# A change to a kernel

A Trainium2 kernel in raw Bass. Each change is traced through the code before it is run; then its result is given, and at the end why.

## The inputs

From the reference program:

~~~python
D_MODEL = 1024
BATCH = 1
SEQ = 512
DEPTH = 1
DEC_BATCH = 8
DEC_SEQ = 16
PAST_LEN = 256
CHUNK = 64
EPS = 1e-6
ROPE_BASE = 10000.0
RET_HEADS = 8
RET_DK = 64
RET_DV = 64
MLA_HEADS = 8
MLA_NOPE = 64
MLA_ROPE = 32
MLA_V = 64
MLA_Q_RANK = 256
MLA_KV_RANK = 256
Q_BLOCK = 128
RET_QK_W = RET_HEADS * RET_DK
RET_V_W = RET_HEADS * RET_DV
MLA_OUT_W = MLA_HEADS * MLA_V
MIX_W = RET_V_W + MLA_OUT_W
IN_COLS = 2 * RET_QK_W + 2 * RET_V_W + MLA_Q_RANK + MLA_KV_RANK + MLA_ROPE
PEER_HEADS = 8
PEER_N_KEYS = 128
PEER_N_EXPERTS = PEER_N_KEYS * PEER_N_KEYS
PEER_DK = 256
PEER_TOPK = 16
PEER_BLOCK = 256
kernel_name = 'hybrid_retention_mla_peer_stream'
_drawn_inputs = setup_inputs
def setup_inputs(seed: int = 0) -> dict:
    key = jax.random.key(seed)
    ks = jax.random.split(key, 20)
    f32 = jnp.float32
    def nrm(k, shape, scale):
        return jax.random.normal(k, shape, f32) * scale
    def gain(k, shape):
        return 1.0 + 0.02 * jax.random.normal(k, shape, f32)
    return {
        'x_prompt': nrm(ks[0], (BATCH, SEQ, D_MODEL), 1.0),
        'x_sample': nrm(ks[1], (DEC_BATCH, DEC_SEQ, D_MODEL), 1.0),
        'cache_mla_ckv': nrm(ks[2], (DEPTH, DEC_BATCH, PAST_LEN, MLA_KV_RANK), 1.0),
        'cache_mla_krope': nrm(ks[3], (DEPTH, DEC_BATCH, PAST_LEN, MLA_ROPE), 1.0),
        'state_retention': nrm(ks[4], (DEPTH, DEC_BATCH, RET_HEADS, RET_DK, RET_DV), 0.5),
        'ln1_w': gain(ks[5], (DEPTH, D_MODEL)),
        'w_in': nrm(ks[6], (DEPTH, D_MODEL, IN_COLS), D_MODEL ** -0.5),
        'ret_gn_w': gain(ks[7], (DEPTH, RET_V_W)),
        'mla_q_norm_w': gain(ks[8], (DEPTH, MLA_Q_RANK)),
        'mla_w_uq': nrm(ks[9], (DEPTH, MLA_Q_RANK, MLA_HEADS, MLA_NOPE + MLA_ROPE), MLA_Q_RANK ** -0.5),
        'mla_kv_norm_w': gain(ks[10], (DEPTH, MLA_KV_RANK)),
        'mla_w_uk': nrm(ks[11], (DEPTH, MLA_KV_RANK, MLA_HEADS, MLA_NOPE), MLA_KV_RANK ** -0.5),
        'mla_w_uv': nrm(ks[12], (DEPTH, MLA_KV_RANK, MLA_HEADS, MLA_V), MLA_KV_RANK ** -0.5),
        'w_o': nrm(ks[13], (DEPTH, MIX_W, D_MODEL), MIX_W ** -0.5),
        'ln2_w': gain(ks[14], (DEPTH, D_MODEL)),
        'peer_w_q': nrm(ks[15], (DEPTH, D_MODEL, PEER_HEADS * PEER_DK), D_MODEL ** -0.5),
        'peer_sub_keys': nrm(ks[16], (DEPTH, PEER_HEADS, 2, PEER_N_KEYS, PEER_DK // 2), (PEER_DK // 2) ** -0.5),
        'peer_u': nrm(ks[17], (DEPTH, PEER_N_EXPERTS, D_MODEL), D_MODEL ** -0.5),
        'peer_v': nrm(ks[18], (DEPTH, PEER_N_EXPERTS, D_MODEL), PEER_HEADS ** -0.5),
        'lnf_w': gain(ks[19], (D_MODEL,)),
    }
def setup_inputs(seed=0):
    import zlib
    import numpy as np
    out = dict(_drawn_inputs(seed))
    spreads = {}
    factors = {'ret_gn_w': 13.089,
     'mla_q_norm_w': 7.588,
     'mla_kv_norm_w': 2.736,
     'lnf_w': 22.76,
     'ln2_w': 13.378}
    for name, (base, spread) in spreads.items():
        noise = np.random.default_rng([zlib.crc32(name.encode()), seed]).standard_normal(out[name].shape)
        drawn = base * np.exp(spread * noise) if base else spread * noise
        out[name] = jnp.asarray(drawn.astype(out[name].dtype))
    for name, factor in factors.items():
        out[name] = (out[name] * factor).astype(out[name].dtype)
    return out
~~~

## The kernel

This version passes the check below. Parts that the changes do not touch are left out, as marked.

~~~python
from contextlib import ExitStack
import numpy as np
import concourse.bass as bass
from concourse import mybir
F32 = mybir.dt.float32
U32 = mybir.dt.uint32
ALU = mybir.AluOpType
ACT = mybir.ActivationFunctionType
AX_X = mybir.AxisListType.X
P = 128
D_MODEL = 1024
SEQ = 512
# ... lines 13 to 17 left out
HEADS = 8
HD = 64
ROPE = 32
RANK = 256
QD = HD + ROPE
IN_COLS = 4 * HEADS * HD + 2 * RANK + ROPE
PROMPT_TILES = SEQ // P
TILES = PROMPT_TILES + 1
SAMPLE = PROMPT_TILES
KD = D_MODEL // P
KEYS = 128
TOPK = 16
EXPERTS = KEYS * KEYS
HP = 2 * HEADS
PICKS = HEADS * TOPK
PARTS = 2
PART_PICKS = PICKS // PARTS
GROUP = 32
SHARE = P // GROUP
ITEMS = P // SHARE
NGROUPS = TILES * PICKS // GROUP
# ... lines 39 to 45 stand in the diff
OFF_CQ, OFF_CKV, OFF_KPE = 2048, 2304, 2560
MASKED = -1e30
LOWEST = -3.0e38
def boundary(t):
    checks = [("keys", 2, 7), ("keys", 3, 7), ("turn_idx", 0, 2), ("pairs", 1, 3), ("best", 2, 6), ("best", 3, 6),
# ... lines 51 to 54 left out
    out = []
    for i, check in enumerate(checks):
# ... lines 57 to 66 stand in the diff
            + [("turn_c", 0, 3), ("q_rope", 0, 4), ("q_nope", 0, 6), ("q_lat", 0, 6), ("q_lat", 1, 4)]
            + [("attend", i, attend) for i in range(HEADS + 3)]
            + [("values_up", 0, 11), ("turn_mix", 0, 4)]
            + [("w_o", i, 6) for i in range(4)]
            + [("residual", 0, 5), ("norm2", 0, 4), ("turn_x2", 0, 5)]
            + [("query", i, 7) for i in range(6)] + [("query", 6, 9), ("query", 7, 9), ("query", 8, 15)] + boundary(t))
DOTS = 2
UNITS = PICKS // DOTS
# ... lines 75 to 81 stand in the diff
    if t == 0:
        return [EARLY.count((step, i)) for step, i, _ in steps_of(t)]
    shares = [share for _, _, share in steps_of(t)]
    total = ENDS[t] - ENDS[t - 1]
    upto = [round(total * sum(shares[:i]) / sum(shares)) for i in range(len(shares) + 1)]
    return [after - before for before, after in zip(upto, upto[1:])]
def unit_span(t, step):
    before = (0, *ENDS)[t] + sum(slot_units(t)[:step])
# ... lines 90 to 92 left out
def group_at(number, later):
    g, at = divmod(number - later, GROUP_UNITS)
    return g - 1 if at == 0 and 1 <= g <= NGROUPS else None
# ... lines 96 to 135 left out
def build(nc, a, out):
    g_sample = [float(np.exp(v * DEC_SEQ)) for v in log_decay()]
    ctx = ExitStack()
    with ctx:
        def sb(name, shape, dt=F32):
            return ctx.enter_context(nc.sbuf_tensor(name, shape, dt))
        def sem(name):
            return ctx.enter_context(nc.semaphore(name))
# ... lines 144 to 146 left out
        WB = 3
        wblk = sb("wblk", [P, WB, D_MODEL])
        PJ, MIX, R = 0, 3072, 4096
# ... lines 150 to 166 left out
        ident = sb("ident", [P, P])
        ln1 = sb("ln1", [P, KD])
        ln2 = sb("ln2", [P, D_MODEL])
        lnf = sb("lnf", [P, D_MODEL])
# ... lines 171 to 175 left out
        ckvt = keys_all[:, 1024:2048].rearrange("p (k n) -> p k n", k=2)
        krt = keys_all[0:ROPE, 2048:2560]
# ... lines 178 to 184 stand in the diff
        pair_idx = sb("pair_idx", [P, 2, PICKS], U32)
        dots = sb("dots", [P, 2, GROUP])
        wgt = sb("wgt", [P, SHARE, GROUP])
        ssq1 = sb("ssq1", [P, TILES])
        rstd1 = sb("rstd1", [P, TILES])
        stat = sb("stat", [P, 64])
# ... lines 191 to 200 left out
        xt_pair = three(wv(R, 2 * D_MODEL), KD)
        stage = three(wv(R + 2 * D_MODEL, 2 * 512), 2)
# ... lines 203 to 205 left out
        pj = wv(PJ, IN_COLS)
# ... lines 207 to 250 left out
        bj = three(wv(MIX + 896, 128).bitcast(U32), HEADS)
        sm = [wv(R + 6144 + PART_PICKS * i, PART_PICKS) for i in range(8)]
# ... lines 253 to 259 stand in the diff
            return F[i][0:parts, :].rearrange("p (k n) -> p k n", k=8)
        xt_in, xs_in, consts_in, small_in = (sem("xt0_in"), sem("xt_pair_in")), (sem("xs0_in"), sem("xs_in")), (sem("consts0_in"), sem("consts_in")), sem("small_in")
# ... lines 262 to 273 left out
        xt_ok, mm_in, ev_in = sem("xt_ok"), sem("mm_in"), sem("ev_in")
        xt_pair_ok, ev_pj = sem("xt_pair_ok"), sem("ev_pj")
# ... lines 276 to 287 left out
        tr_p, ev_pt, mm_pv, ev_pv = sem("tr_p"), sem("ev_pt"), sem("mm_pv"), sem("ev_pv")
# ... lines 289 to 291 left out
        ms_2, root_2, x2_ok, tr_x2, ev_x2 = sem("ms_2"), sem("root_2"), sem("x2_ok"), sem("tr_x2"), sem("ev_x2")
        ev_pq, mm_ps, ev_ps = sem("ev_pq"), sem("mm_ps"), sem("ev_ps")
# ... lines 294 to 306 stand in the diff
        def pieces(t):
            return [(P * j, min(P, nkeys(t) - P * j)) for j in range((nkeys(t) + P - 1) // P)]
        block = ctx.enter_context(nc.Block())
        @block.sync
        def _(sp):
# ... lines 312 to 322 left out
            sp.wait_ge(mm_in, NIN)
# ... lines 324 to 338 left out
            for t in range(TILES):
                if t == SAMPLE:
                    sp.wait_ge(state_ok, SAMPLE)
# ... lines 342 to 358 left out
                sp.dma_start(hbuf[:, t % 2, :], a["x_all"][P * t:P * t + P, :]).then_inc(xres_in, 16)
                if t - 1 in PAIRED:
                    for i in range(2):
                        sp.wait_ge(stored[i], 48 * (t // 2 + 1))
                    sp.dma_start(pj, proj_d[t // 2]).then_inc(pj_in, 16)
                if t == SAMPLE - 1:
                    sp.wait_ge(ev_s, 2 * SAMPLE)
                    sp.dma_start(dmask[:, :, :], a["d_sample"]).then_inc(dmask_in, 16)
                if t == SAMPLE:
                    sp.wait_ge(new_ckv_out, 16)
                    for b in range(DEC_BATCH + 2):
                        if b < DEC_BATCH:
                            if b >= 2:
                                sp.wait_ge(mm_sc, SAMPLE * HEADS + b - 1)
# ... lines 373 to 375 left out
                        if b >= 2:
                            c = b - 2
                            if c >= 2:
                                sp.wait_ge(mm_pv, SAMPLE * HEADS + c - 1)
# ... lines 380 to 384 left out
                for i in range(KD + HP):
# ... lines 386 to 388 left out
                    src = a["w_o"][P * i:P * i + P, :] if i < KD else a["w_q"][i - KD]
                    sp.dma_start(wblk[:, n % WB, :], src).then_inc(wblk_in[n % WB], 16)
                    if t == SAMPLE - 1 and i == KD + 4:
                        sp.wait_ge(ev_pv, SAMPLE * HEADS)
                        sp.wait_ge(outs_done, 32 * SAMPLE)
                        for h in range(ST_BUFS):
                            sp.dma_start(st_buf[h], a["state"][h]).then_inc(st_landed[h], 16)
                if t in PAIRED:
                    for b in range(IN_BLOCKS):
                        n = block_base(t) + KD + HP + b
                        sp.wait_ge(wblk_used, n - WB + 1)
                        if b < IN_BLOCKS - 1:
                            dst, src = wblk[:, n % WB, :], a["w_in"][b // 4, :, D_MODEL * (b % 4):D_MODEL * (b % 4 + 1)]
                        else:
                            dst, src = wblk[:, n % WB, 0:KD * ROPE], a["w_in_pe"]
                        sp.dma_start(dst, src).then_inc(wblk_in[n % WB], 16)
                        if b == 1:
                            sp.wait_ge(mm_ps, 4 * (t + 1))
                            sp.dma_start(xt_pair, a["x_t"][:, :, P * (t + 1):P * (t + 3)]).then_inc(xt_in[1], 16)
# ... lines 408 to 412 left out
            sp.wait_ge(outs_done, 16 * (1 + SAMPLE + TILES))
# ... lines 414 to 416 left out
        def _(pool):
            for cb, buf in loads:
                if cb in (3, 4):
                    pool.wait_ge(mm_in, cb - 2)
                src = a["w_in"][cb] if cb < 5 else a["w_in_pe"]
                pool.dma_start(win[buf].rearrange("p k n -> p (k n)"), src).then_inc(win_in[buf], 16)
            nc.gpsimd.memset(spread_w[:, :, :], 0.0).then_inc(spread_zero, 1)
            pool.wait_ge(mm_in, NIN)
            pool.wait_ge(sq_done, TILES)
            def wait_slot(place):
                if place >= SLOTS:
                    table, n = slot_user[place - SLOTS]
                    if table == "u":
                        pool.wait_ge(dot_ok, n + 1)
                    else:
                        pool.wait_ge(rows_done, n + 1)
            def gather_u(n):
# ... lines 434 to 437 left out
                nc.gpsimd.indirect_dma_start(row_slot[u_place(n) % SLOTS], None, a["u"],
                                             bass.IndirectOffsetOnAxis(eidx[:, t % 2, pick:pick + 1], 0)
                                             ).then_inc(row_in[u_place(n) % SLOTS], 16)
            def gather_v(n):
                t, item = divmod(n, PICKS)
                if item % PART_PICKS == 0:
                    pool.wait_ge(idx_ok, SHARE * (n // PART_PICKS + 1))
                wait_slot(v_place(n))
                nc.gpsimd.indirect_dma_start(row_slot[v_place(n) % SLOTS], None, a["v"],
                                             bass.IndirectOffsetOnAxis(pair_idx[:, t % 2, item:item + 1], 0)
                                             ).then_inc(row_in[v_place(n) % SLOTS], 16)
# ... lines 449 to 454 left out
        def _(pe):
            mm, tr = nc.tensor.matmul, nc.tensor.transpose
            def project_first(cb, buf):
                pe.wait_ge(win_in[buf], 16 * (1 + (cb in (3, 4))))
                pe.wait_ge(xt_ok, KD)
                if cb >= 4:
                    pe.wait_ge(ev_in, cb - 3)
# ... lines 462 to 465 left out
            for cb, buf in loads:
                project_first(cb, buf)
            pe.wait_ge(consts_in[0], 16 * 5)
            def project(t, b):
                p, cb = t // 2, b // 4
# ... lines 471 to 491 stand in the diff
                    dst = f4(g, HD)
                    for i in range(4):
                        last = tr(dst[:, i, :], qk[:, HD * (4 * g + i):HD * (4 * g + i + 1)], ident[:, :])
# ... lines 495 to 502 left out
            def ret_sums(t):
# ... lines 504 to 511 left out
                if t < SAMPLE:
                    if t >= 1:
                        pe.wait_ge(state_ok, t)
                        for h in range(HEADS):
                            last = mm(f8(3)[:, h, :], q_t[:, h, :], state[:, h, :], start=True, stop=True)
                        last.then_inc(mm_os, 1)
                    for h in range(HEADS):
                        last = mm(f8(0, HD)[:, h, :], kdec[:, HD * h:HD * h + HD], v[:, HD * h:HD * h + HD],
# ... lines 520 to 525 stand in the diff
                mm(F[h % 2][:, :], q_t[:, h, :], st_buf[h % ST_BUFS], start=True, stop=True).then_inc(mm_ss, 1)
                if h >= 1:
                    pe.wait_ge(ev_su, h)
                pe.wait_ge(vm_ok, h + 1)
                mm(F[3][0:HD, :], kdec[:, HD * h:HD * h + HD], vmask[h % 2].rearrange("p b e -> p (b e)"),
                   start=True, stop=True).then_inc(mm_su, 1)
            w4 = w_uq[:, :, :].rearrange("p k (h d) -> p k h d", h=HEADS)
            def turn_c(t):
# ... lines 534 to 538 left out
                for k in range(2):
                    tr(f4(2)[:, k, :], cqn[:, P * k:P * k + P], ident[:, :])
                    tr(f4(2)[:, 2 + k, :], kv_new[:, P * k:P * k + P], ident[:, :])
                tr(F[3][0:ROPE, 0:P], kpe, ident[:, :]).then_inc(tr_c, 1)
            def q_rope(t):
                pe.wait_ge(ev_c, t + 1)
                for k in range(2):
# ... lines 546 to 551 stand in the diff
                        last = mm(f4(1)[half, h // 2, :], w4[:, k, h, 0:HD], cq_t[:, k, :], start=(k == 0), stop=(k == 1))
                last.then_inc(mm_qn, 1)
            def q_lat(t, k):
# ... lines 555 to 593 left out
            def turn_probs(t, u):
# ... lines 595 to 598 left out
                for j, (lo, w) in enumerate(pieces(t)):
                    last = tr(F[2][0:w, P * j:P * j + P], prob[u % 2][:, lo:lo + w], ident[:, :])
                last.then_inc(tr_p, 1)
            def values(t, u):
                n = t * HEADS + u
                pe.wait_ge(ev_pt, n + 1)
                if t == SAMPLE:
# ... lines 606 to 611 stand in the diff
                            lhs = ckv[:, j, P * k:P * k + P]
                        else:
                            lhs = ca[u % 2][:, j, P * k:P * k + P] if j < 2 else ca_n[u % 2][:, P * k:P * k + P]
                        last = mm(F[3][:, P * k:P * k + P], lhs, prob_t[u % 2][0:w, P * j:P * j + P],
                                  start=(j == 0), stop=(j == len(pieces(t)) - 1))
                last.then_inc(mm_pv, 1)
            def values_up(t):
                pe.wait_ge(ev_pv, HEADS * (t + 1))
# ... lines 620 to 624 left out
            def turn_mix(t):
                pe.wait_ge(y_ok, t + 1)
                for g in range(2):
                    if g == 1:
                        pe.wait_ge(ev_mo, t + 1)
                    for i in range(4):
                        k = 4 * g + i
                        last = tr(f4(1 + g)[:, i, :], mix[:, P * k:P * k + P], ident[:, :])
                    last.then_inc(tr_mix, 1)
# ... lines 634 to 639 stand in the diff
                    for half, bank in ((0, 3), (1, 0)):
                        last = mm(F[bank][:, :], mix_t[:, k, :], wblk[:, n % WB, 512 * half:512 * half + 512],
                                  start=(k == 0), stop=(k == KD - 1), skip_group_check=True)
# ... lines 643 to 656 stand in the diff
                    pe.wait_ge(ev_pq, 4 * t + g - 1)
                for hp in (2 * i, 2 * i + 1):
                    n = block_base(t) + KD + hp
                    pe.wait_ge(wblk_in[n % WB], 16 * (n // WB + 1))
                    for k in range(KD):
                        last = mm(f4(bank)[:, hp % 4, :], wblk[:, n % WB, P * k:P * k + P], x2_t[:, k, :],
                                  start=(k == 0), stop=(k == KD - 1))
                    last.then_inc(wblk_used, 1)
            def key_scores(t, g):
                if t == 0 and g == 0:
                    pe.wait_ge(gains_in, 16 * 3)
                pe.wait_ge(ev_pq, 4 * t + g + 1)
                if g >= 2:
                    pe.wait_ge(ev_ps, 4 * t + g - 1)
                for i in range(4):
                    hp = 4 * g + i
                    last = mm(f4(1 + g % 2)[:, i, :], pq_t[:, hp, :], subk[:, hp, :], start=True, stop=True)
# ... lines 674 to 690 stand in the diff
                    pe.wait_ge(y_done, t)
                else:
                    pe.wait_ge(ev_in, NIN)
                for c in range(2):
                    last = mm(acc[:, 512 * c:512 * c + 512], ident[:, :], hbuf[:, t % 2, 512 * c:512 * c + 512],
                              start=True, stop=False, skip_group_check=True)
                last.then_inc(sum_ok, 1)
            def add_row(q):
# ... lines 699 to 701 left out
                if i == 0:
                    pe.wait_ge(spread_ok, g + 1)
                pe.wait_ge(row_in[v_place(q) % SLOTS], 16 * (v_place(q) // SLOTS + 1))
                at = 256 * (i % 4) + ROPE * (i // 4)
                for c in range(2):
                    last = mm(acc[ROPE * (i % 4):ROPE * (i % 4) + ROPE, 512 * c:512 * c + 512],
                              spread_w[:, g % 2, at:at + ROPE], row_slot[v_place(q) % SLOTS][:, 512 * c:512 * c + 512],
# ... lines 709 to 715 stand in the diff
            def run_units(t, step):
                for number in unit_span(t, step):
                    unit(number)
            for t in range(TILES):
                for number, (step, i, _) in enumerate(steps_of(t)):
# ... lines 721 to 749 left out
                    elif step == "turn_x2":
                        turn_x2(t)
                    elif step == "query":
                        if i < HEADS:
                            query(t, i)
                        if i >= 2 and i % 2 == 0:
                            key_scores(t, i // 2 - 1)
                    elif step == "project":
# ... lines 758 to 763 stand in the diff
        @block.scalar
        def _(act):
# ... lines 766 to 777 left out
            for cb in range(NIN):
                act.wait_ge(mm_in, cb + 1)
                nc.scalar.activation(pj[:, 512 * cb:512 * cb + width[cb]], banks[cb % 4][:, 0:width[cb]], ACT.Copy,
                                     scale=rstd1[:, 0:1]).then_inc(ev_in, 1)
            def scale_pair(t):
                act.wait_ge(xt_in[1], 16 * (t // 2 + 1))
                for k in range(KD):
                    nc.scalar.activation(xt_pair[:, k, :], xt_pair[:, k, :], ACT.Copy, scale=ln1[:, k:k + 1]
                                         ).then_inc(xt_pair_ok, 1)
            def project(t, cb):
                p, w = t // 2, width[cb]
# ... lines 789 to 799 stand in the diff
                              ).then_inc(stored[cb % 2], 16)
            def turn_qk(t):
# ... lines 802 to 804 left out
                for g in range(4):
                    act.wait_ge(tr_qk, 4 * t + g + 1)
                    dst = (q_t, q_t, k_t, k_t)[g][:, 4 * (g % 2):4 * (g % 2) + 4, :]
                    copy(dst, f4(g, HD)).then_inc(ev_qk, 1)
                nc.scalar.activation(sgm, pj[:, OFF_G:OFF_G + 512], ACT.Exp, scale=-1.0).then_inc(eg_ok, 1)
# ... lines 810 to 814 left out
            def turn_c(t):
# ... lines 816 to 819 left out
                copy(rt, F[3][0:ROPE, 0:P]).then_inc(ev_c, 1)
            def q_nope(t):
                act.wait_ge(mm_qn, t + 1)
                copy(qn_t, f4(1)).then_inc(ev_qn, 1)
            def q_lat(t, k):
                if k == 0:
                    for g, bank in ((0, 3), (1, 0)):
                        act.wait_ge(tr_pe, 2 * t + g + 1)
                        spread_copy(t, qpe_t, slice(4 * g, 4 * g + 4), f4(bank, ROPE)).then_inc(ev_pe, 1)
                for g in range(2):
                    bank = ((1, 2), (3, 0))[k][g]
                    act.wait_ge(mm_ql, 4 * t + 2 * k + g + 1)
                    spread_copy(t, qlat[:, k, :, :], slice(g, HEADS, 2), f4(bank)).then_inc(ev_ql, 1)
            def exps(t, u):
# ... lines 834 to 838 left out
                nc.scalar.activation(prob[u % 2][:, 0:nk], F[u % 2][:, 0:nk], ACT.Exp, scale=SCALE,
                                     bias=stat[:, 24 + u % 2:25 + u % 2],
                                     accum_out=stat[:, 26 + u % 2:27 + u % 2]).then_inc(exp_ok, 1)
# ... lines 842 to 851 left out
            def copy_values(t, u):
                act.wait_ge(mm_pv, t * HEADS + u + 1)
                src = F[3][:, 0:256].rearrange("p (k n) -> p k n", k=2)
                if t < SAMPLE:
                    copy(olat[:, :, u, :], src).then_inc(ev_pv, 1)
                else:
# ... lines 858 to 860 left out
                    last.then_inc(ev_pv, 1)
            def values_up(t):
                act.wait_ge(mm_mo, t + 1)
                copy(mix[:, 512:1024], F[0][:, :]).then_inc(ev_mo, 1)
            def turn_mix(t):
                for g in range(2):
                    act.wait_ge(tr_mix, 2 * t + g + 1)
                    copy(mix_t[:, 4 * g:4 * g + 4, :], f4(1 + g)).then_inc(ev_mix, 1)
            def turn_x2(t):
                for g in range(2):
                    act.wait_ge(tr_x2, 2 * t + g + 1)
                    copy(x2_t[:, 4 * g:4 * g + 4, :], f4(1 + g)).then_inc(ev_x2, 1)
            def copy_queries(t, g):
# ... lines 874 to 876 left out
                copy(pq_t[:, 4 * g:4 * g + 4, :], f4(3 if g % 2 == 0 else 0)).then_inc(ev_pq, 1)
            def copy_key_scores(t, g):
                act.wait_ge(mm_ps, 4 * t + g + 1)
                copy(sc[:, 4 * g:4 * g + 4, :], f4(1 + g % 2)).then_inc(ev_ps, 1)
            def exp_gates(t, part):
                act.wait_ge(bd_ok, PARTS * t + part + 1)
                nc.scalar.activation(sm[1], sm[0], ACT.Exp).then_inc(be_ok, 1)
            def gelu(g):
                act.wait_ge(dot_ok, GROUP * (g + 1))
                nc.scalar.activation(dots[:, g % 2, :], dots[:, g % 2, :], ACT.Gelu).then_inc(gel_ok, 1)
            def fill(g):
                act.wait_ge(tr_w, g + 1)
                if g < 2:
                    act.wait_ge(spread_zero, 1)
                else:
# ... lines 892 to 898 stand in the diff
            def finish(t):
                act.wait_ge(rows_done, PICKS * (t + 1))
                if t >= 1:
                    act.wait_ge(y_out, 16 * t)
                nc.scalar.activation(ybuf[:, :], acc[:, :], ACT.Square, accum_out=stat[:, 36:37]).then_inc(sq_f, 1)
                act.wait_ge(ms_f, t + 1)
                nc.scalar.activation(stat[:, 38:39], stat[:, 37:38], ACT.Sqrt).then_inc(root_f, 1)
# ... lines 906 to 912 stand in the diff
            def run_units(t, step):
                for number in unit_span(t, step):
                    unit(number)
            for t in range(TILES):
                for number, (step, i, _) in enumerate(steps_of(t)):
                    if step == "turn_qk":
                        turn_qk(t)
                    elif step == "silu":
                        act.wait_ge(ms_gn, t + 1)
                        nc.scalar.activation(stat[:, 8:16], stat[:, 0:8], ACT.Sqrt).then_inc(root_gn, 1)
                    elif step == "latents":
                        act.wait_ge(ms_c, t + 1)
                        nc.scalar.activation(stat[:, 18:20], stat[:, 16:18], ACT.Sqrt).then_inc(root_c, 1)
# ... lines 926 to 942 left out
                    elif step == "norm2":
                        act.wait_ge(ms_2, t + 1)
                        nc.scalar.activation(stat[:, 31:32], stat[:, 30:31], ACT.Sqrt).then_inc(root_2, 1)
# ... lines 946 to 958 left out
                    elif step == "project":
                        if i % 4 == 3 or i == IN_BLOCKS - 1:
# ... lines 961 to 966 stand in the diff
        @block.vector
        def _(dve):
            v = nc.vector
            steps = [0]
            def link(ins):
                steps[0] += 1
                ins.then_inc(dve_step, 1)
                dve.wait_ge(dve_step, steps[0])
# ... lines 975 to 990 left out
            for k in range(KD):
                v.tensor_scalar(xt[:, k, :], xt[:, k, :], ln1[:, k:k + 1], None, ALU.mult).then_inc(xt_ok, 1)
# ... lines 993 to 1001 left out
            def rotate_qk(t):
                if t == 0:
                    dve.wait_ge(ev_in, NIN)
                elif t - 1 in PAIRED:
                    dve.wait_ge(picks_ok, PARTS * t)
                    dve.wait_ge(ev_pj, 12 * (t // 2 + 1))
                else:
                    dve.wait_ge(picks_ok, PARTS * t)
# ... lines 1010 to 1016 left out
            def ret_scores(t):
                if t == SAMPLE:
                    dve.wait_ge(dmask_in, 16)
                for g in range(2):
                    dve.wait_ge(mm_s, 2 * t + g + 1)
                    v.tensor_tensor(s_td[g], f4(g), dmask[:, 4 * g:4 * g + 4, :], ALU.mult).then_inc(ev_s, 1)
            def sample_state(h):
# ... lines 1024 to 1029 left out
                v.tensor_tensor(ost[0], f8(h % 2), row(q_sample[:, h, :], HD), ALU.mult).then_inc(ev_ss, 1)
# ... lines 1031 to 1033 left out
                v.scalar_tensor_tensor(st_buf[h % ST_BUFS], st_buf[h % ST_BUFS], g_sample[h], F[3][0:HD, :],
                                       ALU.mult, ALU.add).then_inc(ev_su, 1)
            def ret_norm(t):
# ... lines 1037 to 1039 left out
                else:
# ... lines 1041 to 1049 left out
                    else:
                        link(v.tensor_tensor(state[:, :, :], state[:, :, :], row(s_decay[:, :], HD), ALU.mult))
                        v.tensor_tensor(state[:, :, :], state[:, :, :], f8(0, HD), ALU.add).then_inc(state_ok, 1)
# ... lines 1053 to 1058 left out
                v.tensor_scalar(var, var, 1.0 / HD, EPS, ALU.mult, ALU.add).then_inc(ms_gn, 1)
            def silu(t):
# ... lines 1061 to 1070 left out
                v.tensor_tensor(mix[:, 0:512], ret_o, sgm, ALU.mult).then_inc(y_ok, 1)
# ... lines 1072 to 1080 left out
            def latents(t):
# ... lines 1082 to 1086 left out
                v.scalar_tensor_tensor(kv, pj[:, OFF_CKV:OFF_CKV + RANK], stat[:, 19:20], kvw[:, :],
                                       ALU.mult, ALU.mult).then_inc(c_ok, 1)
                rotate(kpe, pj[:, OFF_KPE:OFF_KPE + ROPE], ktmp, cos32[:, t, :], sin32[:, t, :], 1, ROPE // 2
                       ).then_inc(kpe_ok, 1)
            def maxima(t, u):
# ... lines 1092 to 1099 left out
                v.tensor_scalar(stat[:, 24 + u % 2:25 + u % 2], stat[:, 20 + u % 2:21 + u % 2], -SCALE, None,
                                ALU.mult).then_inc(nm_ok, 1)
            def normalise(t, u):
# ... lines 1103 to 1105 left out
                link(v.reciprocal(stat[:, 28 + u % 2:29 + u % 2], stat[:, 26 + u % 2:27 + u % 2]))
                v.tensor_scalar(prob[u % 2][:, 0:nk], prob[u % 2][:, 0:nk], stat[:, 28 + u % 2:29 + u % 2], None,
                                ALU.mult).then_inc(p_ok, 1)
            def residual(t):
                h = hbuf[:, t % 2, :]
                dve.wait_ge(wblk_used, block_base(t) + KD)
# ... lines 1112 to 1118 stand in the diff
                if t == 0:
# ... lines 1120 to 1126 stand in the diff
                    last = v.max(vals[:, i, 0:8], values_of(i))
                link(last)
# ... lines 1129 to 1149 left out
            def places(t, part):
# ... lines 1151 to 1153 left out
                place = bj[:, heads].rearrange("p h k -> p (h k)")
# ... lines 1155 to 1163 left out
            def gates(t, part):
# ... lines 1165 to 1169 left out
                dve.wait_ge(be_ok, PARTS * t + part + 1)
                link(v.tensor_reduce(stat[:, 48:48 + PART], three(sm[1], PART), AX_X, ALU.add))
                link(v.reciprocal(stat[:, 48:48 + PART], stat[:, 48:48 + PART]))
                v.tensor_tensor(three(gate[:, t % 2, cols], PART), three(sm[1], PART), row(stat[:, 48:48 + PART], TOPK),
                                ALU.mult).then_inc(picks_ok, 1)
            def key_top16(t, g):
                dve.wait_ge(ev_ps, 4 * t + g + 1)
                top16(range(4 * g, 4 * g + 4), lambda i: sc[:, i, :], tv, ti)
            def best(i):
                top16(range(2 * i, 2 * i + 2), lambda i: candf[:, i % PART, :], bv, bj)
            def turn_idx(t, part):
# ... lines 1181 to 1187 stand in the diff
            def weigh(g):
                t, at = divmod(g, PICKS // GROUP)
                cols = slice(GROUP * at, GROUP * at + GROUP)
                dve.wait_ge(gel_ok, g + 1)
                if g >= 1:
# ... lines 1193 to 1206 stand in the diff
                v.tensor_scalar(stat[:, 37:38], stat[:, 36:37], 1.0 / D_MODEL, EPS, ALU.mult, ALU.add
                                ).then_inc(ms_f, 1)
                dve.wait_ge(root_f, t + 1)
                link(v.reciprocal(stat[:, 39:40], stat[:, 38:39]))
                v.scalar_tensor_tensor(ybuf[:, :], acc[:, :], stat[:, 39:40], lnf[:, :],
                                       ALU.mult, ALU.mult).then_inc(y_done, 1)
# ... lines 1213 to 1285 left out
def kernel(**inputs):
# ... lines 1287 to 1295 left out
    arrays.update(
# ... lines 1297 to 1302 left out
        ln2=spread(x["ln2_w"][0]), lnf=spread(x["lnf_w"]),
# ... lines 1304 to 1307 left out
        w_o=con(x["w_o"][0]),
# ... lines 1309 to 1334 left out
~~~

## The check

Each version is built for the chip and then run in the instruction-level simulator with its race detector on. The run must end, and the outputs must be finite and agree with the reference within bounds. A version can fail by a data race, a semaphore race, a deadlock, NaN or inf, wrong values, a read of memory that it has not written, or a refusal by the build. The simulator fills memory that was never written with NaN and refuses most reads of bytes that still belong to an earlier tile.

## Change 1, to the kernel above

~~~diff
--- before.py
+++ after.py
@@ -39,7 +39,7 @@
 PAIRED = (0, 2)
 IN_BLOCKS = 21
 ST_BUFS = 5
-SLOTS = 15
+SLOTS = 16
 LAG = 16
 SCALE = float(QD) ** -0.5
 OFF_Q, OFF_K, OFF_V, OFF_G = 0, 512, 1024, 1536
@@ -57,10 +57,22 @@
         out.append(check)
         out += [("project", b, 4) for b in range(cuts[i], cuts[i + 1])]
     return out + [("turn_idx", 1, 2)] + [("project", b, 7) for b in range(cuts[-1], IN_BLOCKS)]
+WEIGHED_AT = {1: {("ret_sums", 0): 0, ("attend", 6): 1, ("query", 8): 2},
+              2: {("ret_sums", 0): 3, ("attend", 6): 4, ("turn_x2", 0): 5, ("project", 8): 6},
+              3: {("ret_sums", 0): 7, ("attend", 4): 8, ("w_o", 3): 9, ("query", 8): 10},
+              4: {("ret_sums", 0): 11, ("attend", 2): 12, ("w_o", 3): 13, ("query", 8): 14}}
+FIRST_LEFT = 15
 def block_base(t):
     return t * (KD + HP) + IN_BLOCKS * sum(s < t for s in PAIRED)
 def steps_of(t):
-    attend = (4, 5, 6, 8, 7)[t]
+    out = []
+    for step, i, share in stages_of(t):
+        out.append((step, i, share))
+        if (step, i) in WEIGHED_AT.get(t, {}):
+            out.append(("weigh", WEIGHED_AT[t][(step, i)], 1))
+    return out
+def stages_of(t):
+    attend = (4, 5, 8, 8, 7)[t]
     states = [("state", i, 5) for i in range(HEADS)] if t == SAMPLE else []
     return ([("rotate", 0, 9), ("turn_qk", 0, 6), ("ret_scores", 0, 6), ("ret_sums", 0, 8)] + states
             + [("ret_norm", 0, 11), ("silu", 0, 14), ("stats", 0, 2), ("latents", 0, 4)]
@@ -75,7 +87,7 @@
 GROUP_UNITS = GROUP // DOTS
 V_AFTER = GROUP_UNITS + LAG // DOTS
 ALL_UNITS = UNITS * TILES + V_AFTER
-ENDS = (17, 58, 122, 186, 250)
+ENDS = (17, 64, 131, 191, 253)
 EARLY = ((("pairs", 1), ("best", 3), ("places", 1), ("gates", 1))
          + tuple(("project", b) for b in range(IN_BLOCKS - 9, IN_BLOCKS)) + (("project", 14), ("project", 16), ("project", 18), ("project", 20)))
 def slot_units(t):
@@ -178,7 +190,7 @@
         st_buf = [keys_all[0:HD, 512 * i:512 * i + 512] for i in range(ST_BUFS)]
         state = sb("state", [HD, HEADS, HD])
         hbuf = sb("hbuf", [P, 2, D_MODEL])
-        xn2 = sb("xn2", [P, 2, D_MODEL])
+        xn2 = sb("xn2", [P, D_MODEL])
         ybuf = sb("ybuf", [P, D_MODEL])
         eidx = sb("eidx", [P, 2, PICKS], U32)
         gate = sb("gate", [P, 2, PICKS])
@@ -253,7 +265,16 @@
         eidx_f = [wv(R + 6656 + 256 * i, 256) for i in range(PARTS)]
         F = [ctx.enter_context(nc.psum_tensor(f"F{i}", [P, 512], F32)) for i in range(4)]
         acc = ctx.enter_context(nc.psum_tensor("acc", [P, D_MODEL], F32))
-        W = [ctx.enter_context(nc.psum_tensor(f"W{i}", [P, 512], F32)) for i in range(2)]
+        xps = ctx.enter_context(nc.psum_tensor("xps", [P, D_MODEL], F32))
+        def weigh_bank(g):
+            if g >= FIRST_LEFT:
+                return F[g % 2][:, 0:P]
+            t, place = next((t, place) for t in WEIGHED_AT for place in WEIGHED_AT[t] if WEIGHED_AT[t][place] == g)
+            if place[0] == "attend":
+                return F[3][:, 0:P]
+            return F[{"ret_sums": 1, "w_o": 1, "turn_x2": 3, "query": 0, "project": 2}[place[0]]][:, 0:P]
+        def weighed(t, step):
+            return next((g + 1 for place, g in WEIGHED_AT.get(t, {}).items() if place[0] in step), None)
         def f4(i, parts=P):
             return F[i][0:parts, :].rearrange("p (k n) -> p k n", k=4)
         def f8(i, parts=P):
@@ -294,13 +315,13 @@
         bd_ok, be_ok, picks_ok = sem("bd_ok"), sem("be_ok"), sem("picks_ok")
         eidx_f_ok, tr_idx, idx_ok = sem("eidx_f_ok"), sem("tr_idx"), sem("idx_ok")
         row_in = [sem(f"row_in{i}") for i in range(SLOTS)]
-        dot_ok, rows_done = sem("dot_ok"), sem("rows_done")
+        xps_ok, dot_ok, rows_done = sem("xps_ok"), sem("dot_ok"), sem("rows_done")
         gel_ok, wgt_ok, tr_w, spread_zero, spread_ok = (sem("gel_ok"), sem("wgt_ok"), sem("tr_w"),
                                                         sem("spread_zero"), sem("spread_ok"))
         sq_f, ms_f, root_f, y_done = sem("sq_f"), sem("ms_f"), sem("root_f"), sem("y_done")
         loads = [(0, 0), (1, 1), (2, 2), (3, 0), (4, 1), (5, 3)]
         NIN = len(loads)
-        banks = [acc[:, 0:512], acc[:, 512:1024], W[0][:, :], W[1][:, :]]
+        banks = [acc[:, 0:512], acc[:, 512:1024], xps[:, 0:512], xps[:, 512:1024]]
         width = [512] * 5 + [ROPE]
         def nkeys(t):
             return P * (t + 1) if t < SAMPLE else PAST + DEC_SEQ
@@ -471,21 +492,23 @@
                 n = block_base(t) + KD + HP + b
                 if b == 0:
                     pe.wait_ge(xt_pair_ok, KD * (p + 1))
-                if b % 4 == 0:
-                    if cb < 2:
-                        pe.wait_ge(ev_ps, 4 * t + 3 + cb)
-                    else:
-                        pe.wait_ge(ev_pj, 12 * p + 2 * (cb - 1))
+                    pe.wait_ge(ev_ps, 4 * (t + 1))
+                elif b % 4 == 0:
+                    pe.wait_ge(ev_pj, 12 * p + 2 * cb)
                 pe.wait_ge(wblk_in[n % WB], 16 * (n // WB + 1))
                 ks = range(2 * (b % 4), 2 * (b % 4) + 2) if cb < 5 else range(KD)
                 for i, k in enumerate(ks):
                     for tile in range(2):
-                        last = mm(F[2 * (cb % 2) + tile][:, 0:width[cb]], xt_pair[:, k, P * tile:P * tile + P],
+                        last = mm(F[tile][:, 0:width[cb]], xt_pair[:, k, P * tile:P * tile + P],
                                   wblk[:, n % WB, width[cb] * i:width[cb] * i + width[cb]],
                                   start=(k == 0), stop=(k == KD - 1), skip_group_check=True)
                 last.then_inc(wblk_used, 1)
             def turn_qk(t):
                 pe.wait_ge(qk_ok, t + 1)
+                if t >= 1:
+                    pe.wait_ge(idx_ok, SHARE * PARTS * t)
+                if t >= 2:
+                    pe.wait_ge(spread_ok, weighed(t - 1, ("query", "project")))
                 if t - 1 in PAIRED:
                     pe.wait_ge(ev_pj, 12 * (t // 2 + 1))
                 for g in range(4):
@@ -520,6 +543,8 @@
                                   start=True, stop=True)
                     last.then_inc(mm_up, 1)
             def sample_state(h):
+                if h == 1:
+                    pe.wait_ge(spread_ok, weighed(SAMPLE, ("ret_sums",)))
                 if h >= 2:
                     pe.wait_ge(ev_ss, h - 1)
                 pe.wait_ge(st_landed[h % ST_BUFS], 16 * (h // ST_BUFS + 1))
@@ -546,6 +571,8 @@
                     last = mm(F[0][:, 0:256], cq_t[:, k, :], w4[:, k, :, HD:QD], start=(k == 0), stop=(k == 1))
                 last.then_inc(mm_pe, 1)
             def q_nope(t):
+                if t >= 1:
+                    pe.wait_ge(spread_ok, weighed(t, ("ret_sums",)))
                 for h in range(HEADS):
                     half = slice(HD * (h % 2), HD * (h % 2) + HD)
                     for k in range(2):
@@ -606,6 +633,8 @@
                     pe.wait_ge(values_in[u % 2], 32 * (u // 2 + 1))
                 if u >= 1:
                     pe.wait_ge(ev_pv, n)
+                if ("attend", u + 2) in WEIGHED_AT.get(t, {}):
+                    pe.wait_ge(spread_ok, weighed(t, ("attend",)))
                 for k in range(2):
                     for j, (lo, w) in enumerate(pieces(t)):
                         if t < SAMPLE:
@@ -634,6 +663,8 @@
             def w_o(t, i):
                 if i == 0:
                     pe.wait_ge(ev_mix, 2 * (t + 1))
+                    if t >= 1:
+                        pe.wait_ge(spread_ok, weighed(t, ("attend",)))
                 for k in (2 * i, 2 * i + 1):
                     n = block_base(t) + k
                     pe.wait_ge(wblk_in[n % WB], 16 * (n // WB + 1))
@@ -643,14 +674,18 @@
                     last.then_inc(wblk_used, 1)
             def turn_x2(t):
                 pe.wait_ge(x2_ok, t + 1)
+                if weighed(t, ("w_o",)):
+                    pe.wait_ge(spread_ok, weighed(t, ("w_o",)))
                 for g in range(2):
                     for i in range(4):
                         k = 4 * g + i
-                        last = tr(f4(1 + g)[:, i, :], xn2[:, t % 2, P * k:P * k + P], ident[:, :])
+                        last = tr(f4(1 + g)[:, i, :], xn2[:, P * k:P * k + P], ident[:, :])
                     last.then_inc(tr_x2, 1)
             def query(t, i):
                 if i == 0:
                     pe.wait_ge(ev_x2, 2 * (t + 1))
+                    if weighed(t, ("turn_x2",)):
+                        pe.wait_ge(spread_ok, weighed(t, ("turn_x2",)))
                 g = i // 2
                 bank = 3 if g % 2 == 0 else 0
                 if g >= 2 and i % 2 == 0:
@@ -674,17 +709,21 @@
                 last.then_inc(mm_ps, 1)
             def turn_idx(t, part):
                 pe.wait_ge(eidx_f_ok, PARTS * t + part + 1)
-                if t >= 1:
-                    pe.wait_ge(idx_ok, SHARE * (PARTS * (t - 1) + part + 1))
+                if part == 1:
+                    pe.wait_ge(idx_ok, SHARE * (PARTS * t + 1))
                 for g in range(2):
-                    last = tr(W[1][:, 256 * part + P * g:256 * part + P * g + P], eidx_f[part][:, P * g:P * g + P],
+                    last = tr(F[3][:, 256 * part + P * g:256 * part + P * g + P], eidx_f[part][:, P * g:P * g + P],
                               ident[:, :])
                 last.then_inc(tr_idx, 1)
             def weigh(g):
                 pe.wait_ge(wgt_ok, g + 1)
-                if g >= 2:
+                if g > FIRST_LEFT:
                     pe.wait_ge(spread_ok, g - 1)
-                tr(W[0][:, P * (g % 2):P * (g % 2) + P], wgt[:, :, :].rearrange("p q k -> p (q k)"), ident[:, :]
+                for t in WEIGHED_AT:
+                    for step, i in WEIGHED_AT[t]:
+                        if step == "attend" and WEIGHED_AT[t][(step, i)] == g:
+                            pe.wait_ge(ev_pv, HEADS * t + i - 2)
+                tr(weigh_bank(g), wgt[:, :, :].rearrange("p q k -> p (q k)"), ident[:, :]
                    ).then_inc(tr_w, 1)
             def first_sum(t):
                 if t >= 1:
@@ -709,7 +748,7 @@
                               start=False, stop=False, skip_group_check=True)
                 last.then_inc(rows_done, 1)
             def unit(number):
-                if group_at(number, 6) is not None:
+                if group_at(number, 6) is not None and group_at(number, 6) >= FIRST_LEFT:
                     weigh(group_at(number, 6))
                 for n in rows_at(number):
                     add_row(n)
@@ -758,6 +797,8 @@
                         project(t, i)
                     elif step == "turn_idx":
                         turn_idx(t, i)
+                    elif step == "weigh":
+                        weigh(i)
                     run_units(t, number)
             for number in units_left():
                 unit(number)
@@ -789,11 +830,11 @@
                 act.wait_ge(wblk_used, block_base(t) + KD + HP + min(4 * cb + 4, IN_BLOCKS))
                 if t == 0 and cb == 0:
                     act.wait_ge(rstd1_ok, 2)
-                nc.scalar.activation(pj[:, 512 * cb:512 * cb + w], F[2 * (cb % 2)][:, 0:w], ACT.Copy,
+                nc.scalar.activation(pj[:, 512 * cb:512 * cb + w], F[0][:, 0:w], ACT.Copy,
                                      scale=rstd1[:, t + 1:t + 2]).then_inc(ev_pj, 1)
                 if 3 * p + cb // 2 > 0:
                     act.wait_ge(stored[cb % 2], 16 * (3 * p + cb // 2))
-                nc.scalar.activation(stage[:, cb % 2, 0:w], F[2 * (cb % 2) + 1][:, 0:w], ACT.Copy,
+                nc.scalar.activation(stage[:, cb % 2, 0:w], F[1][:, 0:w], ACT.Copy,
                                      scale=rstd1[:, t + 2:t + 3]).then_inc(ev_pj, 1)
                 act.wait_ge(ev_pj, 12 * p + 2 * cb + 2)
                 act.dma_start(proj_d[p, :, 512 * cb:512 * cb + w], stage[:, cb % 2, 0:w]
@@ -892,7 +933,7 @@
                     act.wait_ge(rows_done, ITEMS * (g - 1))
                 for q in range(SHARE):
                     part = slice(GROUP * q, GROUP * q + GROUP)
-                    src = W[0][part, P * (g % 2):P * (g % 2) + P].rearrange("p (j x) -> p j x", j=4)[:, :, q:ROPE:SHARE]
+                    src = weigh_bank(g)[part, :].rearrange("p (j x) -> p j x", j=4)[:, :, q:ROPE:SHARE]
                     dst = spread_w[part, g % 2, :].rearrange("p (j x) -> p j x", j=4)[:, :, q:256:ROPE + SHARE]
                     last = copy(dst, src)
                 last.then_inc(spread_ok, 1)
@@ -906,7 +947,7 @@
             def unit(number):
                 if group_at(number, 0) is not None:
                     gelu(group_at(number, 0))
-                if group_at(number, 6) is not None:
+                if group_at(number, 6) is not None and group_at(number, 6) >= FIRST_LEFT:
                     fill(group_at(number, 6))
                 if finish_at(number) is not None:
                     finish(finish_at(number))
@@ -961,6 +1002,8 @@
                             project(t, i // 4)
                     elif step == "picks":
                         exp_gates(t, i)
+                    elif step == "weigh":
+                        fill(i)
                     run_units(t, number)
             for number in units_left():
                 unit(number)
@@ -1112,7 +1155,7 @@
                 dve.wait_ge(xres_in, 16 * (t + 1))
                 v.tensor_tensor(h[:, 0:512], h[:, 0:512], F[3][:, :], ALU.add)
                 link(v.tensor_tensor(h[:, 512:1024], h[:, 512:1024], F[0][:, :], ALU.add))
-                link(v.tensor_tensor_reduce(xn2[:, t % 2, :], h, h, 1.0, 0.0, ALU.mult, ALU.add, stat[:, 30:31]))
+                link(v.tensor_tensor_reduce(xn2[:, :], h, h, 1.0, 0.0, ALU.mult, ALU.add, stat[:, 30:31]))
                 v.tensor_scalar(stat[:, 30:31], stat[:, 30:31], 1.0 / D_MODEL, EPS, ALU.mult, ALU.add
                                 ).then_inc(ms_2, 1)
             def norm2(t):
@@ -1120,7 +1163,7 @@
                     dve.wait_ge(gains_in, 16 * 3)
                 dve.wait_ge(root_2, t + 1)
                 link(v.reciprocal(stat[:, 31:32], stat[:, 31:32]))
-                v.scalar_tensor_tensor(xn2[:, t % 2, :], hbuf[:, t % 2, :], stat[:, 31:32], ln2[:, :],
+                v.scalar_tensor_tensor(xn2[:, :], hbuf[:, t % 2, :], stat[:, 31:32], ln2[:, :],
                                        ALU.mult, ALU.mult).then_inc(x2_ok, 1)
             def top16(span, values_of, vals, idx):
                 for i in span:
@@ -1181,7 +1224,7 @@
                 dve.wait_ge(tr_idx, PARTS * t + part + 1)
                 for q in range(SHARE):
                     held = slice(GROUP * q, GROUP * q + GROUP)
-                    src = W[1][held, 256 * part:256 * part + 256].rearrange("p (g j x) -> p g j x", g=2, j=4)
+                    src = F[3][held, 256 * part:256 * part + 256].rearrange("p (g j x) -> p g j x", g=2, j=4)
                     dst = pair_idx[held, t % 2, PART_PICKS * part:PART_PICKS * part + PART_PICKS]
                     v.tensor_copy(dst.rearrange("p (g m j) -> p g j m", g=2, j=4), src[:, :, :, q:ROPE:SHARE]
                                   ).then_inc(idx_ok, 1)
@@ -1193,14 +1236,21 @@
                     dve.wait_ge(tr_w, g)
                 v.tensor_tensor(wgt[:, :, :], mid(dots[:, g % 2, :], SHARE), mid(gate[:, t % 2, cols], SHARE), ALU.mult
                                 ).then_inc(wgt_ok, 1)
+            def first_dot(t):
+                if t >= 1:
+                    dve.wait_ge(dot_ok, PICKS * t)
+                else:
+                    dve.wait_ge(ev_in, NIN)
+                v.tensor_copy(xps[:, :], xn2[:, :]).then_inc(xps_ok, 1)
+                dve.wait_ge(xps_ok, t + 1)
             def dot(n):
                 g, k = divmod(n, GROUP)
                 if n % PICKS == 0:
-                    dve.wait_ge(x2_ok, n // PICKS + 1)
+                    first_dot(n // PICKS)
                 at = u_place(n)
                 dve.wait_ge(row_in[at % SLOTS], 16 * (at // SLOTS + 1))
                 v.tensor_tensor_reduce(row_slot[at % SLOTS], row_slot[at % SLOTS],
-                                       xn2[:, n // PICKS % 2, :], 1.0, 0.0, ALU.mult, ALU.add,
+                                       xps[:, :], 1.0, 0.0, ALU.mult, ALU.add,
                                        dots[:, g % 2, k:k + 1]).then_inc(dot_ok, 1)
             def finish(t):
                 dve.wait_ge(sq_f, t + 1)
~~~

### Trace

1. The hunks, in order.
   - `SLOTS` 15→16: one more row slot and one more `row_in` semaphore.
   - `WEIGHED_AT` and `FIRST_LEFT` pin weigh groups 0..14 to named steps. `steps_of` inserts them, and tile 2's attend share becomes 8.
   - `ENDS` becomes (17,64,131,191,253).
   - `xn2` loses its second half.
   - `W[0]`, `W[1]` become `xps`. `weigh_bank` chooses F banks, `weighed` gives the `spread_ok` counts, and `xps_ok` is new.
   - PE `project` uses F0/F1 only. `turn_qk`, `sample_state`, `q_nope`, `values`, `w_o`, `turn_x2` and `query` gain `spread_ok` waits.
   - `turn_idx` moves to F3. `weigh` has new waits, and `unit` weighs only from group 15.
   - ACT: `project`, `fill` and `unit` follow the new banks and steps.
   - DVE: `xn2` is single, F3 is read in `turn_idx`, and `first_dot` copies to `xps`.

2. Space. F has four banks, `acc` two and `xps` two, which makes eight. In SBUF the extra 4096-byte slot is paid for by the 4096 bytes removed from `xn2`. The semaphore total is left out; the change adds two.

3. Legality of `dot`. It reads `row_slot` in SBUF and `xps` in PSUM. The Trainium skill (PSUM) allows VectorE one PSUM tensor input, and the fp32 write is legal. `weigh` and `turn_idx` are fp32 transposes from PE, read by ACT or DVE.

4. Does the lost `x2_ok` wait leave `first_dot` reading `xn2` early? `norm2` writes it on DVE. Before the first dot of tile 0, the early units start at `("pairs", 1)`, after key sorting whose `top16` ends in `link(last)`. That waits for a later DVE instruction on a strict FIFO engine, so `norm2` is finished. Tile 1's copy is at unit 64, the first unit of tile 2. Tile 2's copy is at unit 128, in tile 2's last steps. Tile 3's is at 192 in tile 4, and tile 4's at 256 among the units left. Each falls after its own `norm2`.

5. Can `residual(t+1)` overwrite `xn2` first? Tile 1's unit 64 runs in tile 2's first steps, long before `residual(2)`. Unit 128 precedes tile 3. Unit 192 is the second unit of tile 4. PE's `turn_x2` reads precede the query results that DVE awaited. Closed.

6. `xps` reuse: `dve.wait_ge(dot_ok, PICKS * t)` covers the previous dots, and `ev_in` at `NIN` covers ACT's reads of `banks`. `xps_ok` covers the copy's own readers.

7. `ret_sums` weighs (0, 3, 7, 11) use F1, after both score banks were needed as inputs. The lines of `ret_sums` with its waits are left out. The next F1 writer is `q_nope`, or `sample_state(1)` on tile 4. Both wait for `spread_ok`; for tile 4 `weighed` gives 12.

8. Attend weighs use F3. For group 1, i=6 on tile 1, PE waits `ev_pv` 8+4=12, so heads 0..3 are copied. With `HEADS + 3` attend steps the values lag is three, so head 3 is the last one issued. `values(1,4)` has `("attend", 6)` in the table and waits `spread_ok` 2. On tile 4, i=2, the wait is 32, and `values(4,0)` waits 13. Its earlier F3 user is `q_lat`, whose copies the scores need; that wait is among the lines left out.

9. Could ACT be in `fill` while PE awaits `ev_pv`? Head 7 must be copied by step 10, which gives ACT the same lag of three, so its copy precedes `fill` in order.

10. Late weighs.
    - w_o uses F1 after `ev_mix`, and `turn_x2` waits for the fill.
    - turn_x2 on tile 2 uses F3 after `x2_ok`, and `query(2,0)` waits 6.
    - query 8 uses F0 after `key_scores(t,3)` waited `ev_pq` 4t+4. `turn_qk(2)` waits 3 and `turn_qk(4)` waits 11.
    - project 8 uses F2 after `ev_ps` 4(t+1), and `turn_qk(3)` waits 7.
    - Group 15 uses F1. Group 16 uses F0 and waits `spread_ok` 15, which covers group 14.

11. `project`: cb 0 waits for all `ev_ps`, and F0 is free by `ev_pq`. For cb=1 the wait is 12p+2, both copies of cb 0; for cb=5 it is 12p+10. No other start flag falls into F0 or F1 while these sums are open: `turn_idx` is in F3 and group 6 in F2.

12. `turn_idx`: part 0 follows the copied queries in F3. Part 1 waits `idx_ok` 8t+4, so DVE has left the bank. `turn_qk(t)` waits 8t.

13. Deadlock by placement. Group g has its gelu at unit 16(g+1), and its rows start at 16g+24 by `V_AFTER`. A pinned weigh must lie between these.
    - Tile 1's printed shares reach 266 before the boundary, plus the weighs. Group 2 stands at 268 shares and must precede unit 56, so at most 39 of 47 units may have run. That needs a total above about 318.9, hence a boundary of 50 or more.
    - The printed boundary part is 33 and the rest is left out, so this is tight but not refuted.
    - Group 1 stands at 119 shares, about 17 or 18 units, or unit 34. Its gelu at 32 has run.

14. Tile 3, with a total near 353. Group 7 stands after 5 units (131..135), before 136. Group 8 stands after 21 (..151), before 152. Group 9 is at about 166 against 168, and group 10 at about 181 against 184. In tile 4 the points are about 195, 214, 229 and 244 against 200, 216, 232 and 248.

15. Tile 2: group 5 stands at 226 shares of 67 units. It needs unit 96 to have run, so a total of at most about 465. The project cuts are left out; twelve early blocks of share 4 and nine of 7 give about 464. The placing fits such a total. DVE's own `weigh` unit is also left out.

16. Other buffers. `fill` keeps `rows_done` for `spread_w`, and `wgt` keeps `tr_w`. `pair_idx` reuse is ordered through PE's rows before `tr_idx`.

17. Weighing: every bank handover has a wait with the right count. The riskiest new access is group 1's transpose in F3 between two heads, closed by `ev_pv` and by `spread_ok` in `values`. What stays open is a deadlock from step placement at groups 2 and 5, which rests on lines left out. The forecast is a pass, with deadlock as the main alternative.

Verdict before the run: it passes the check (chance of passing: 71 in 100).

### Result

The version passed the check. It also gave the right result on a Trainium2 chip.

## Why change 1 passed

A near version failed with a data race:

~~~text
PsumBankConflict: PSUM bank conflict (core 0): Activation READ(F3) and the earlier PE WRITE(F3) both use PSUM bank 3, partitions 0-31, and nothing orders them: the earlier instruction is PE instruction #655 and engine Activation is only synchronized with PE instructions through #648.
Prior Instruction I-6521 :  PE Matmult out=[dt.float32@F3_set+128:[[512, 128], [1, 128]]] in=[dt.float32@work_set+10560:[[12992, 128], [1, 128]], dt.float32@keys_all_set+384:[[2560, 128], [1, 128]]] start_tensor_calc=False stop_tensor_calc=True tile_size=(128, 128) tile_position=(0, 0)  update:S[mm_pv]++1
[cut]
~~~

From that version to this one (the hunks that bear on the fault; 6 others are left out):

~~~diff
--- before.py
+++ after.py
@@ -58,8 +58,8 @@
         out += [("project", b, 4) for b in range(cuts[i], cuts[i + 1])]
     return out + [("turn_idx", 1, 2)] + [("project", b, 7) for b in range(cuts[-1], IN_BLOCKS)]
-WEIGHED_AT = {1: {("ret_sums", 0): 0, ("attend", 5): 1, ("best", 2): 2},
-              2: {("ret_sums", 0): 3, ("attend", 9): 4, ("query", 1): 5, ("project", 8): 6},
-              3: {("ret_sums", 0): 7, ("attend", 6): 8, ("w_o", 3): 9, ("best", 2): 10},
-              4: {("ret_sums", 0): 11, ("attend", 4): 12, ("w_o", 3): 13, ("best", 2): 14}}
+WEIGHED_AT = {1: {("ret_sums", 0): 0, ("attend", 6): 1, ("query", 8): 2},
+              2: {("ret_sums", 0): 3, ("attend", 6): 4, ("turn_x2", 0): 5, ("project", 8): 6},
+              3: {("ret_sums", 0): 7, ("attend", 4): 8, ("w_o", 3): 9, ("query", 8): 10},
+              4: {("ret_sums", 0): 11, ("attend", 2): 12, ("w_o", 3): 13, ("query", 8): 14}}
 FIRST_LEFT = 15
 def block_base(t):
@@ -269,9 +269,9 @@
         def weigh_bank(g):
             if g >= FIRST_LEFT:
-                return F[0][:, P * (g % 2):P * (g % 2) + P]
+                return F[g % 2][:, 0:P]
             t, place = next((t, place) for t in WEIGHED_AT for place in WEIGHED_AT[t] if WEIGHED_AT[t][place] == g)
             if place[0] == "attend":
-                return F[3][:, 256:256 + P]
-            return F[{"ret_sums": 1, "w_o": 1, "query": 1, "best": 0, "project": 2}[place[0]]][:, 0:P]
+                return F[3][:, 0:P]
+            return F[{"ret_sums": 1, "w_o": 1, "turn_x2": 3, "query": 0, "project": 2}[place[0]]][:, 0:P]
         def weighed(t, step):
             return next((g + 1 for place, g in WEIGHED_AT.get(t, {}).items() if place[0] in step), None)
@@ -634,4 +634,6 @@
                 if u >= 1:
                     pe.wait_ge(ev_pv, n)
+                if ("attend", u + 2) in WEIGHED_AT.get(t, {}):
+                    pe.wait_ge(spread_ok, weighed(t, ("attend",)))
                 for k in range(2):
                     for j, (lo, w) in enumerate(pieces(t)):
@@ -716,4 +720,8 @@
                 if g > FIRST_LEFT:
                     pe.wait_ge(spread_ok, g - 1)
+                for t in WEIGHED_AT:
+                    for step, i in WEIGHED_AT[t]:
+                        if step == "attend" and WEIGHED_AT[t][(step, i)] == g:
+                            pe.wait_ge(ev_pv, HEADS * t + i - 2)
                 tr(weigh_bank(g), wgt[:, :, :].rearrange("p q k -> p (q k)"), ident[:, :]
                    ).then_inc(tr_w, 1)
~~~

The easiest place to break is bank 3 during attention, where `values` and the pinned weigh share F3. Two orders are needed. `pe.wait_ge(ev_pv, HEADS * t + i - 2)` in `weigh` keeps the transpose off the bank until `copy_values` has read it. In `values`, `if ("attend", u + 2) in WEIGHED_AT.get(t, {})` with `pe.wait_ge(spread_ok, weighed(t, ("attend",)))` holds the next head until `fill` has read. On tile 1 these are `ev_pv` 12, heads 0 to 3 copied, and `spread_ok` 2 before `values(1, 4)`.

The near version had neither line. Its message names a PE matmul that increments `mm_pv`, at F3+128, with stop set and stationary offset 384. Offset 384 is j=1, k=1, and a stop at j=1 means two pieces, so tile 1. The Activation read is likely `fill(1)`, which there read `F[3][:, 256:256 + P]`. The columns are disjoint, yet the message reports the bank. The PSUM page of the Trainium skill gives the same rule: two engines must be kept apart by bank and 32-partition quadrant, not by address. The separate columns therefore protected nothing.

The trace in hindsight. The forecast was right. Step 8 decided it: the `ev_pv` and `spread_ok` waits around the attend weighs, the place where the near version failed. Recounted, it holds: 8+6-2=12 and `values(1,4)` on tile 1, 32+2-2=32 and `values(4,0)` on tile 4. The budgets of steps 13 to 15 also recount: 268, 318.9 and 226 shares.

Step 9 rested on an assumed ACT order for `copy_values`. Step 7 left the waits of `ret_sums` open. Steps 13 to 15 used a guessed boundary total, and step 15 guessed the project cuts. The pass settles the deadlock doubt at groups 2 and 5, and the chip run gave the right result.

To carry over. When a transpose borrows a PSUM bank between two accumulations, check both handovers: the previous reader finished before the transpose, and the borrowed data read before the next matmul. Separate columns in one bank do not replace either wait.
